# Two-block transformer: hybrid mixer, memory attention, gated feed-forward, convolution, differential attention

A Trainium2 kernel in raw Bass, and a series of changes to it. Each change is traced through the code, then its result is given.

The kernel keeps the 256 rows of `X` in SBUF and sends each projection through `chunk`, with weights loaded into `RAW` and split into high and low parts `WHI` and `WLO` for TensorE. Each engine has a `Queue`: an instruction waits on tokens of the form (semaphore, count), and a signalled instruction or a DMA returns a new token. Independent work such as transposes, filters and normalisation is held as Python closures in the deque `bg`, taken from its left end while projections are emitted. Buffers from offset `AR` upwards are reused by successive stages, so a writer has to wait on tokens that cover the earlier readers of those bytes. PSUM banks are handed out in rings by `take`, and `b.read` records the last reader of a bank.

## The inputs

The reference program's inputs, by name, type and shape:

~~~text
x: float32 [1, 256, 2048]
mem: float32 [1, 256, 2048]
norm_g: float32 [1, 3, 2048]
w_in: float32 [1, 2048, 5152]
gla_gk_w: float32 [1, 2, 16, 256]
gla_gk_b: float32 [1, 2, 256]
gla_norm_g: float32 [1, 128]
hy_conv_w: float32 [1, 3, 1536]
hy_ffn_w1: float32 [1, 33, 64]
hy_ffn_b1: float32 [1, 64]
hy_ffn_w2: float32 [1, 64, 64]
hy_ffn_b2: float32 [1, 64]
hy_ffn_w3: float32 [1, 64, 2048]
hy_sin_freq: float32 [1, 64]
hy_decay: float32 [1, 2, 2, 512]
hy_skip: float32 [1, 2, 512]
sc_conv_w: float32 [1, 3, 512]
grp_norm_g: float32 [1, 3, 512]
w_out: float32 [1, 2048, 2048]
mem_norm_g: float32 [2048]
w_xq: float32 [1, 2048, 2048]
w_xkv: float32 [1, 2048, 4096]
w_xo: float32 [1, 2048, 2048]
w_gate_up: float32 [1, 2048, 11264]
w_down: float32 [1, 5632, 2048]
final_norm_g: float32 [2048]
a_norm_g_2: float32 [1, 2048]
a_w_in_2: float32 [1, 2048, 6144]
a_dw_w_2: float32 [1, 31, 2048]
a_dw_b_2: float32 [1, 2048]
a_ln_g_2: float32 [1, 2048]
a_ln_b_2: float32 [1, 2048]
a_w_out_2: float32 [1, 2048, 2048]
kv_norm_g_2: float32 [2048]
w_kv_2: float32 [2048, 4096]
k_norm_g_2: float32 [128]
b_norm_g_2: float32 [1, 2048]
b_w_in_2: float32 [1, 2048, 4096]
b_q_norm_g_2: float32 [1, 128]
b_lambda_2: float32 [1, 4, 128]
b_subln_g_2: float32 [1, 256]
b_w_out_2: float32 [1, 2048, 2048]
~~~

## The kernel

This version passes the check below. Parts that the changes do not touch are left out, as marked.

~~~python
import math
from collections import deque
import numpy as np
import concourse.bass as bass
from concourse import mybir
F32 = mybir.dt.float32
F32R = mybir.dt.float32r
U32 = mybir.dt.uint32
AF = mybir.ActivationFunctionType
AL = mybir.AluOpType
AX = mybir.AxisListType
P = 128
T = 256
D = 2048
EPS = 1e-6
KB = 1024
DFF = 5632
CW = 31
LAM_INIT = 0.8 - 0.6 * math.exp(-0.3)
GAINS = [
    ("norm", "norm_g", 48, 0, 0), ("mem", "mem_norm_g", 16, 0, 48), ("anorm", "a_norm_g_2", 16, 0, 64),
    ("kvn", "kv_norm_g_2", 16, 0, 80), ("bn", "b_norm_g_2", 16, 0, 96), ("lng", "a_ln_g_2", 16, 0, 112),
# ... lines 23 to 26 left out
HYV = [("hy_ffn_b1", 53), ("hy_ffn_b2", 54), ("hy_sin_freq", 55)]
NGRP = 6
class Queue:
    def __init__(self, sem):
        self.sem, self.count, self.seen, self.todo = sem, 0, {}, []
    def wait(self, *after):
        for sem, value in flat(after):
            if self.seen.get(id(sem), 0) < value:
                self.seen[id(sem)] = value
                self.todo.append(lambda e, s=sem, v=value: e.wait_ge(s, v))
    def __call__(self, build, *after, signal=True):
        self.wait(*after)
        if not signal:
# ... lines 40 to 43 left out
        return self.sem, self.count
    def dma(self, line, out, in_, *after):
        self.wait(*after)
        line[1] += 16
        self.todo.append(lambda e: e.dma_start(out, in_).then_inc(line[0], 16))
        return line[0], line[1]
    def run(self, eng):
# ... lines 51 to 59 left out
    def __init__(self, ap):
        self.ap, self.read = ap, None
def build_program(nc, I, C, out, upto=99, dbg=None):
    base = (nc.sbuf_base + 31) // 32 * 32
    def at(name, kb, shape, dt=F32):
        return nc.alloc_sbuf_tensor_at(name, [P] + shape, dt, offset=base + int(kb * KB))
    sems = {}
    def sem(name):
        sems[name] = nc.alloc_semaphore(name)
        return sems[name]
    pe, act, dve, pool, sp = (Queue(sem(f"s_{n}")) for n in ("pe", "act", "dve", "pool", "sp"))
    X = at("X", 0, [2, D])
    Ahi, Alo = at("Ahi", 16, [16, T], F32R), at("Alo", 32, [16, T], F32R)
    RAW = at("RAW", 48, [4, 2048])
    WHI, WLO = at("WHI", 80, [4, 1024], F32R), at("WLO", 96, [4, 1024], F32R)
    IDN = at("IDN", 112, [128])
    ONE = at("ONE", 112.5, [128])
    GC = at("GC", 113, [NGRP, 128])
    TMP = at("TMP", 116, [1024])
    ST = at("ST", 120, [256])
    MSK = at("MSK", 121, [256])
    AR = 122
    banks = [nc.alloc_psum_tensor(f"ps{i}", [P, 512], F32) for i in range(8)]
# ... lines 83 to 85 left out
    def take(ring):
        b = ring.popleft()
        ring.append(b)
        return b
    def copy_a(o, i, *after, scale=1.0, func=AF.Copy, bias=None, acc=None):
        kw = {} if bias is None else {"bias": bias}
        if acc is not None:
            kw["accum_out"] = acc
        return act(lambda e: e.activation(o, i, func, scale=scale, **kw), *after)
    def copy_v(o, i, *after):
        return dve(lambda e: e.tensor_copy(o, i), *after)
    def tt(o, a, b, op, *after, q=None):
        return (q or dve)(lambda e: e.tensor_tensor(o, a, b, op), *after)
    def ts(o, a, s1, op0, s2, op1, *after, q=None):
        if op1 is None:
            return (q or dve)(lambda e: e.tensor_scalar(o, a, s1, None, op0), *after)
        return (q or dve)(lambda e: e.tensor_scalar(o, a, s1, s2, op0, op1), *after)
    def stt(o, a, s, b, op0, op1, *after):
        return dve(lambda e: e.scalar_tensor_tensor(out=o, in0=a, scalar=s, in1=b, op0=op0, op1=op1), *after)
    def mm(o, l, r, start, stop, *after, signal=False):
        return pe(lambda e: e.matmul(o, l, r, start=start, stop=stop, skip_group_check=True), *after, signal=signal)
    def tr(o, i, *after, signal=False, n=P):
        return pe(lambda e: e.transpose(o, i, IDN[0:n, 0:n]), *after, signal=signal)
    def f(ap):
        return ap.bitcast(F32)
    def line(name):
        return [sem(name), 0]
    l_id, l_g, l_c = line("d_id"), line("d_g"), line("d_c")
    GRAW = at("GRAW", AR + 66, [NGRP, 128])
    sp.dma(l_id, IDN[:, :], C["ident"])
    t_id = sp.dma(l_id, GRAW[0:48, 0, :], I["norm_g"].flatten().rearrange("(r c) -> r c", c=128))
    t_x = {}
    def load_x(q):
        s = slice(q * 512, (q + 1) * 512)
        l_q = line(f"d_x{q}")
        for t in range(2):
            t_x[q] = sp.dma(l_q, X[:, t, s], I["x"][0, t * P:(t + 1) * P, s])
    load_x(0)
    z0 = pool(lambda e: e.memset(GRAW[:, 1:6, :], 0.0))
    t_one = pool(lambda e: e.memset(ONE[:, :], 1.0))
    t_half = pool(lambda e: e.memset(ST[:, 0:8], -0.5))
    HALF = ST[:, 0:8]
    def load_gains():
        for name, src, n, g, r in GAINS[1:]:
            a = I[src]
            while len(a.shape) > 1:
                a = a.flatten()
            pool.dma(l_g, GRAW[r:r + n, g, :], a.rearrange("(r c) -> r c", c=128), z0)
        for src, r in HYV:
            pool.dma(l_g, GRAW[r:r + 1, 1, 0:64], I[src])
        dw = I["a_dw_w_2"].flatten().rearrange("(r c) -> r c", c=128)
        for g in range(4):
            n = min(128, CW * 16 - g * 128)
            t = pool.dma(l_g, GRAW[0:n, 2 + g, :], dw[g * 128:g * 128 + n, :])
        return t
    t_g = load_gains()
    t_msk = pool.dma(line("d_msk"), MSK[:, :], C["masks"])
    b = take(pa)
    t = tr(b.ap[:, 0:48], GRAW[0:48, 0, :], t_id, signal=True, n=48)
    b.read = t_gn = copy_v(GC[:, 0, 0:48], b.ap[:, 0:48], t)
    t_late = {}
    def turn_gains():
        for g0 in (0, 3):
            b = take(pa)
            for g in range(g0, g0 + 3):
                t = tr(b.ap[:, (g - g0) * 128:(g - g0 + 1) * 128], GRAW[:, g, :], t_id, t_g, z0, b.read, signal=g == g0 + 2)
            if g0 == 0:
                copy_v(GC[:, 0, 48:128], b.ap[:, 48:128], t)
                b.read = copy_v(GC[:, 1:3, :], b.ap[:, 128:384].rearrange("p (g c) -> p g c", c=128), t)
            else:
                b.read = t_late["gc"] = copy_v(GC[:, 3:6, :], b.ap[:, 0:384].rearrange("p (g c) -> p g c", c=128), t)
                t_gc.append(b.read)
    where = {name: (g, r) for name, _, _, g, r in GAINS}
    def gain(name, k=0):
        g, r = where[name]
        return GC[:, g, r + k:r + k + 1]
    def tap(j, kt):
        r = j * 16 + kt
        return GC[:, 2 + r // 128, r % 128:r % 128 + 1]
    chunks = []
    def plan(name, c0, w, r0=0, kt=16, n=1, order=None):
        W = I[name]
        W = W[0] if len(W.shape) == 3 else W
# ... lines 169 to 191 left out
    for W, c0, w, r0, kt, order in chunks:
        per = 4 if w == 512 else 16
        for k in order:
            src = W[r0 + k * P:r0 + (k + per) * P, c0:c0 + w].rearrange("(k p) c -> p k c", p=P)
            ks = 2 if w == 512 else 16
            for h in range(per // ks):
                halves.append((len(pieces), h * ks * w, ks, w))
            pieces.append((src, per, w))
    lines = [line(f"d_w{i}") for i in range(4)]
    landed, taken, hi_at, lo_at, used = {}, {}, {}, {}, {}
    state = {"dma": 0, "split": 0, "half": 0, "chunk": 0, "pool": False, "rate": 1, "due": 0}
    def load_piece():
        n = state["dma"]
        if n >= len(pieces):
            return
        state["dma"] += 1
        src, per, w = pieces[n]
        dst = RAW[:, n % 4, 0:per * w].rearrange("p (k c) -> p k c", c=w)
        landed[n] = sp.dma(lines[n % 4], dst, src, taken.get(n - 4))
    for q in range(4):
        load_piece()
        if q < 3:
            load_x(q + 1)
    def split_half():
        h = state["split"]
        if h >= len(halves):
            return
        state["split"] += 1
        n, o, ks, w = halves[h]
        raw = RAW[:, n % 4, o:o + ks * w]
        hi, lo = WHI[:, h % 4, 0:ks * w], WLO[:, h % 4, 0:ks * w]
        hi_at[h] = copy_a(hi, raw, landed[n], used.get(h - 4))
        on_pool = state["pool"] and h % state["pool"] == 0
        lo_at[h] = tt(lo, raw, f(hi), AL.subtract, landed[n], hi_at[h], used.get(h - 4), q=pool if on_pool else dve)
        if h + 1 == len(halves) or halves[h + 1][0] != n:
            taken[n] = [lo_at[j] for j in range(h, max(h - 8, -1), -1) if halves[j][0] == n]
            load_piece()
    bg = deque()
    def chunk(xT, ready, consume):
        _, _, w, _, kt, order = chunks[state["chunk"]]
        state["chunk"] += 1
        xhi, xlo = xT
        pair = take(gemm_banks)
        k = 0
# ... lines 236 to 267 left out
    def drain():
        while bg:
            bg.popleft()()
    stat = [8]
    def cols(n):
        if stat[0] + n > 256:
            stat[0] = 8
        stat[0] += n
        return ST[:, stat[0] - n:stat[0]]
    def rstd(ss, width, after):
        n = ss.shape[-1]
        r = cols(n)
        t = ts(r, ss, 1.0 / width, AL.mult, EPS, AL.add, after, q=pool)
        return r, pool(lambda e: e.tensor_tensor(r, r, HALF[:, 0:n], AL.pow), t, t_half)
    def squares(src, junk, ready, free=None):
        ss = cols(2)
        toks = [copy_a(junk[:, t, :], src[:, t, :], ready, free, func=AF.Square, acc=ss[:, t:t + 1]) for t in range(2)]
        r, t = rstd(ss, D, toks)
        return r, t, toks
    def squares_later(src, junk, ready, free=None):
        ss, r, tr_, toks = cols(2), cols(2), [], []
        def go(t):
            toks.append(copy_a(junk[:, t, :], src[:, t, :], ready, free, func=AF.Square, acc=ss[:, t:t + 1]))
            if t == 1:
                u = ts(r, ss, 1.0 / D, AL.mult, EPS, AL.add, toks, q=pool)
                tr_.append(pool(lambda e: e.tensor_tensor(r, r, HALF[:, 0:2], AL.pow), u, t_half))
        return r, tr_, toks, [lambda: go(0), lambda: go(1)]
    def to_T(src, dst, kts, g, ready, free=None, tag=None):
        hi, lo = dst
        done = {}
        for k0 in range(kts[0], kts[1], 2):
            b = take(pa)
            for k in (k0, k0 + 1):
                for t in range(2):
                    o = (k - k0) * T + t * P
                    last = tr(b.ap[:, o:o + P], src(t, k), t_id, ready, b.read, signal=(k > k0 and t == 1))
            if g is None:
                o, i = hi[:, k0:k0 + 2, :], b.ap[:, :].rearrange("p (k c) -> p k c", c=T)
                th = copy_a(o, i, last, free)
                tl = tt(lo[:, k0:k0 + 2, :], i, f(o), AL.subtract, last, th, free)
                done[k0] = done[k0 + 1] = [th, tl]
            else:
                i = [b.ap[:, j * T:(j + 1) * T] for j in range(2)]
                th = [copy_a(hi[:, k0 + j, :], i[j], last, free, t_late.get("gc"), t_gn, scale=g(k0 + j)) for j in range(2)]
                for j in range(2):
                    k = k0 + j
                    done[k] = stt(lo[:, k, :], i[j], g(k), f(hi[:, k, :]), AL.mult, AL.subtract, last, th, free)
            b.read = [done[k0], done[k0 + 1]]
        return done
    def nat(buf):
        return lambda t, k: buf[:, t, k * P:(k + 1) * P]
    A = (Ahi, Alo)
    def add_x(i, xready, S=None):
        def consume(ps, t):
            c = slice(i * 512, (i + 1) * 512)
            r = [tt(X[:, h, c], ps[h], X[:, h, c], AL.add, t, xready) for h in range(2)]
            if S is None:
                return r
            if i == 0:
                S["ss"] = cols(8)
            q = [copy_a(ps[h], X[:, h, c], r[h], func=AF.Square, acc=S["ss"][:, 4 * h + i:4 * h + i + 1]) for h in range(2)]
            if "dst" in S:
                for k in (4 * i, 4 * i + 2):
                    bg.append(lambda k=k: S["T"].update(to_T(nat(X), S["dst"], (k, k + 2), S["gain"], r, S["free"])))
            if i == 3:
                ss = cols(2)
                a = dve(lambda e: e.tensor_reduce(ss, S["ss"].rearrange("p (h c) -> p h c", c=4), AX.X, AL.add), q)
                S["r"], S["rt"] = rstd(ss, D, a)
            return q
        return consume
    dumps = []
    l_dbg = line("d_dbg") if dbg else None
    def dump(name, ap, *after):
        if dbg and name in dbg:
            dumps.append(sp.dma(l_dbg, dbg[name], ap, *after))
            for q in (pe, act, dve, pool, sp):
                q.wait(dumps[-1])
    MIX = at("MIX", AR, [2, D])
    HS = at("HS", AR + 16, [2, 5, 512])
    FD = at("FD", AR + 36, [2, 512])
    FC = at("FC", AR + 40, [2, 512])
    IDF = at("IDF", AR + 44, [4, T])
    CC = at("CC", AR + 48, [2, 128])
    ALT = at("ALT", AR + 49, [2, 128])
    HX = at("HX", AR + 50, [2, 2, 512])
    U = at("U", AR + 58, [2, 512])
    UP = at("UP", AR + 62, [2, 512])
    UN = at("UN", AR + 66, [2, 512])
    CWB = at("CWB", AR + 70, [3, 512])
    Y = at("Y", AR + 76, [4, 512])
    hT = {}
    def x_T(k):
        return lambda: hT.update(to_T(nat(X), A, (k, k + 2), lambda k: gain("norm", k), t_x[k // 4]))
    x_T(0)()
    x_T(2)()
    bg.extend(x_T(k) for k in range(4, 16, 2))
    r1, tr1, mix_free, steps = squares_later(X, MIX, [t_x[q] for q in range(4)])
    bg.extend(steps)
    bg.append(turn_gains)
    t_gc = []
    LP, LAM = at("LP", AR + 60, [4, 128]), at("LAM", AR + 84.5, [8])
    lam = cols(4)
    t_lam = pool.dma(line("d_lp"), LP[0:1, :, :], I["b_lambda_2"], landed[1])
    t_lp = []
    def find_lambda():
        u = tt(LP[0:1, 0:4:2, :], LP[0:1, 0:4:2, :], LP[0:1, 1:4:2, :], AL.mult, t_lam)
        t_lp.append(dve(lambda e: e.tensor_reduce(lam[0:1, 0:2], LP[0:1, 0:4:2, :], AX.X, AL.add), u))
        u = copy_a(lam[0:1, 0:2], lam[0:1, 0:2], t_lp, func=AF.Exp)
        u = tt(lam[0:1, 2:3], lam[0:1, 0:1], lam[0:1, 1:2], AL.subtract, u)
        t_late["lam1"] = ts(lam[0:1, 3:4], lam[0:1, 2:3], LAM_INIT, AL.add, None, None, u)
    def spread_lambda():
        b = take(pa)
        t = mm(b.ap[:, 0:1], ONE[0:1, :], lam[0:1, 3:4], True, True, t_late["lam1"], t_one, b.read, signal=True)
        b.read = t_late["lam"] = ts(LAM[:, 0:1], b.ap[:, 0:1], -1.0, AL.mult, None, None, t)
    for o, c in ((FD, "fd"), (FC, "fc"), (IDF, "idf"), (CC, "cc"), (ALT, "alt")):
        t_c = pool.dma(l_c, o[:, :, :], C[c], landed[2])
    l_f, l_dec, l_sk = line("d_f"), line("d_dec"), line("d_sk")
    W1 = at("W1", AR + 50, [64])
    W2 = at("W2", AR + 50.25, [64])
    FT = at("FT", AR + 50.5, [T])
    S1 = at("S1", AR + 51.5, [T])
    S2 = at("S2", AR + 52.5, [T])
    S3 = at("S3", AR + 53.5, [T])
    W3 = at("W3", AR + 26, [2048])
    DEC = at("DEC", AR + 58, [1024])
    WIN = at("WIN", AR + 62, [1024])
    HF = at("HF", AR + 66, [2, 1024])
    ED = at("ED", AR + 74, [2, 1024])
    t_f = pool.dma(l_f, W1[0:33, :], I["hy_ffn_w1"][0])
    t_f = pool.dma(l_f, W2[0:64, :], I["hy_ffn_w2"][0])
    t_f = pool.dma(l_f, FT[0:33, :], C["feats"])
    t_w3 = pool.dma(line("d_hw3"), W3[0:64, :], I["hy_ffn_w3"][0])
    HB1, HB2, HFQ = (GC[0:64, 1, r:r + 1] for r in (53, 54, 55))
    MAGIC = 12582912.0
# ... lines 402 to 404 left out
    def sine(ps, bias, o, after):
# ... lines 406 to 411 left out
        return copy_a(o, o, a, func=AF.Sin)
    def filt1():
        b = take(pa)
        t = mm(b.ap[0:64, 0:T], W1[0:33, :], FT[0:33, :], True, True, t_f, b.read, signal=True)
        f_state["h1"] = b.read = sine(b.ap[0:64, 0:T], HB1, S1[0:64, :], t)
    def filt2():
        b = take(pa)
        t = mm(b.ap[0:64, 0:T], W2[0:64, :], S1[0:64, :], True, True, f_state["h1"], b.read, signal=True)
# ... lines 420 to 449 left out
    def filt4(o, j):
        def go():
            b = take(pa)
            for t in range(2):
                if j < 4:
                    lhs = FD[:, t, j * 128:(j + 1) * 128]
                else:
                    lhs = FD4[:, t, :]
                rhs = ED[:, t, 512:1024] if j in (2, 3) else ED[:, t, 0:512]
                if j == 2:
                    lhs = FD2[:, t, :]
                last = mm(b.ap[:, :], lhs, rhs, t == 0, t == 1, f_state["ed"], t_c, t_l, b.read, signal=t == 1)
            b.read = copy_a(HS[:, o, j, :], b.ap[:, :], last, mix_free)
            f_state["free"] = [last]
            f_state[o, j] = b.read
        return go
    FD2 = at("FD2", AR + 54.5, [2, 128])
    FD4 = at("FD4", AR + 55.5, [2, 128])
    l_fd = line("d_fd")
    pool.dma(l_fd, FD2[:, :, :], C["fd2"])
    t_l = pool.dma(l_fd, FD4[:, :, :], C["fd4"])
    bg.extend([filt1, find_lambda, spread_lambda, filt2, lambda: None, lambda: None])
    for o in range(2):
        bg.extend([filt3(o), lambda: None])
        bg.extend(filt4(o, j) for j in range(5))
    l_u, l_cw = line("d_u"), line("d_cw")
    m = {"conv": None, "edge": None}
    def shift(ready):
        e0 = dve(lambda e: e.memset(UP[0:1, 0, :], 0.0), m["conv"], m["filt"])
        e1 = dve(lambda e: e.memset(UN[:, 1, :], 0.0), m["conv"], m["filt"])
        pool.dma(l_u, UP[1:P, :, :], U[0:P - 1, :, :], ready, m["conv"], m["filt"])
        pool.dma(l_u, UP[0:1, 1, :], U[P - 1:P, 0, :])
        pool.dma(l_u, UN[0:P - 1, 0, :], U[1:P, 0, :], e1)
        pool.dma(l_u, UN[P - 1:P, 0, :], U[0:1, 1, :])
        return e0, pool.dma(l_u, UN[0:P - 1, 1, :], U[1:P, 1, :])
    def short(dst, edges, ready, w_ready):
        e0, tu = edges
        def wb(j):
            return CWB[:, j, :].unsqueeze(1).to_broadcast([P, 2, 512])
        a = tt(dst, U[:, :, :], wb(1), AL.mult, ready, w_ready)
        b = tt(UP[:, :, :], UP[:, :, :], wb(0), AL.mult, tu, w_ready, e0)
        c = tt(UN[:, :, :], UN[:, :, :], wb(2), AL.mult, tu, w_ready)
        a = tt(dst, dst, UP[:, :, :], AL.add, a, b)
        a = tt(dst, dst, UN[:, :, :], AL.add, a, c)
        m["conv"] = a
        return a
    def load_cw(src, c0):
        w = src[0, :, c0:c0 + 512].partition_broadcast(P)
        return pool.dma(l_cw, CWB[:, :, :], w, m["conv"], m["filt"])
    def mixslice(i):
        return MIX[:, :, i * 512:(i + 1) * 512]
    def hy_consume(i):
        def consume(ps, t):
            while "done" not in f_state:
                bg.popleft()()
            m["filt"] = m["filt"] or f_state["done"]
            dst = mixslice(2) if i == 0 else HX[:, i - 1, :, :]
            w_ready = load_cw(I["hy_conv_w"], i * 512)
            reads = [copy_a(U[:, h, :], ps[h], t, m["conv"], m["filt"], scale=r1[:, h:h + 1]) for h in range(2)]
            edges = shift(reads)
            def later():
                m["hy", i] = short(dst, edges, reads, w_ready)
            bg.extend([lambda: None, later])
            return reads
        return consume
    m["filt"] = None
    def finish_filters():
        f_state["done"] = [f_state[1, 4], f_state["free"]]
    bg.append(finish_filters)
    def group_norm(buf, k, ready):
        ss = cols(2)
        toks = [copy_a(TMP[:, h * 512:(h + 1) * 512], buf[:, h, :], ready, m.get("tmp"), func=AF.Square, acc=ss[:, h:h + 1])
                for h in range(2)]
        r, t = rstd(ss, 512, toks)
        m["tmp"] = toks
        m["g", k] = [ts(buf[:, h, :], buf[:, h, :], r[:, h:h + 1], AL.mult, None, None, t, toks) for h in range(2)]
    def long_conv(src, o, gate, ready, key):
        s = {}
        def spectrum(a):
            def go():
                br, bi = (take(pa), take(pa)) if a == 0 else (take(pb), take(pb))
                for b, j in ((br, a), (bi, 2 + a)):
                    for t in range(2):
                        last = mm(b.ap[:, :], FD[:, t, j * 128:(j + 1) * 128], src[:, t, :], t == 0, t == 1, t_c,
                                  m[ready], b.read, signal=t == 1)
                    s["z", j] = last
                re, im, sw = HS[:, o, a, :], HS[:, o, 2 + a, :], HS[:, o, 4 if a == 0 else 1, :]
                yr, yi = Y[:, a, :], Y[:, 2 + a, :]
                t0, t1 = TMP[:, 0:512], TMP[:, 512:1024]
                zr, zi, fr = s["z", a], s["z", 2 + a], m.get("tmp")
                p = tt(yr, br.ap[:, :], re, AL.mult, zr, f_state["done"], m.get("yfree"))
                q = tt(t0, bi.ap[:, :], im, AL.mult, zi, fr)
                p2 = tt(yi, br.ap[:, :], im, AL.mult, zr, m.get("yfree"))
                q2 = tt(t1, bi.ap[:, :], sw, AL.mult, zi, fr)
                x1 = tt(yr, yr, t0, AL.subtract, p, q)
                x2 = tt(yi, yi, t1, AL.add, p2, q2)
                br.read = bi.read = [p2, q2]
                m["tmp"] = [x1, x2]
                s["y", a] = [x1, x2]
            return go
        def back(t):
            def go():
                b = take(pb)
                for j in range(4):
                    last = mm(b.ap[:, :], IDF[:, j, t * P:(t + 1) * P], Y[:, j, :], j == 0, j == 3, s["y", 0], s["y", 1],
                              b.read, signal=j == 3)
                m["yfree"] = last
                b.read = tt(src[:, t, :], b.ap[:, :], gate[:, t, :], AL.mult, last, m[key + "g"])
                s["o", t] = b.read
                if t == 1:
                    m[key] = [s["o", 0], s["o", 1]]
            return go
        return [spectrum(0), spectrum(1), lambda: None, lambda: None, back(0), back(1), lambda: None]
    xT = hT
    def gla_g(ps, t):
        while not tr1:
            bg.popleft()()
        m["silu"] = [copy_a(MIX[:, h, 0:512], ps[h], t, mix_free, tr1, func=AF.Silu, scale=r1[:, h:h + 1]) for h in range(2)]
        return m["silu"]
    def sc_b(ps, t):
        m["scb"] = [copy_a(MIX[:, h, 1536:2048], ps[h], t, mix_free, tr1, scale=r1[:, h:h + 1]) for h in range(2)]
        return m["scb"]
    chunk(A, xT, gla_g)
    chunk(A, xT, sc_b)
    for i in range(3):
        chunk(A, xT, hy_consume(i))
    def start_hyena():
        m["h0g"], m["h1g"] = m["hy", 1], m["hy", 2]
# ... lines 578 to 583 left out
    def sc_c(ps, t):
        m["scc"] = [copy_a(U[:, h, :], ps[h], t, m["conv"], scale=r1[:, h:h + 1]) for h in range(2)]
        return m["scc"]
    def sc_h(ps, t):
# ... lines 588 to 599 left out
    FU = at("FU", AR + 36, [2, 512])
# ... lines 601 to 603 left out
            def go():
                if g == 0:
                    m["fy"] = [take(pb), take(pb)]
                    m["fyfree"] = [b.read for b in m["fy"]]
                b = take(pa)
                for s in range(2):
                    last = mm(b.ap[:, :], FU[:, s, g * 128:(g + 1) * 128], FC[:, s, :], s == 0, s == 1, r, t_c, b.read,
                              signal=s == 1)
                buf = (g % 2) * 512
                b.read = c = copy_v(TMP[:, buf:buf + 512], b.ap[:, :], last, m.get("tmp") if g == 0 else m.get(("fb", g % 2)))
                for s in range(2):
                    o = m["fy"][s].ap[:, g * 128:(g + 1) * 128]
                    mm(o, TMP[:, buf + s * P:buf + (s + 1) * P], CC[:, 0, :], True, False, c, m["fyfree"])
                    last2 = mm(o, TMP[:, buf + T + s * P:buf + T + (s + 1) * P], CC[:, 1, :], False, True, signal=s == 1)
                m["fb", g % 2] = last2
                if g == 0:
                    m["fb", 1] = m.get("tmp")
                if g == 3:
                    m["tmp"] = last2
                if g == 3:
                    c = [copy_a(MIX[:, s, 512:1024], m["fy"][s].ap[:, :], last2, m["scd"]) for s in range(2)]
                    for s in range(2):
                        m["fy"][s].read = c[s]
                    group_norm(mixslice(1), 1, c)
# ... lines 628 to 630 left out
    QK = at("QK", AR + 58, [2, 512])
    QT, KT_ = at("QT", AR + 62, [2, T]), at("KTg", AR + 64, [2, T])
    LR = at("LR", AR + 66, [2, 32])
    LRT = at("LRT", AR + 66.5, [2, T])
    GKW = at("GKW", AR + 68.5, [2, T])
    RST = at("RST", AR + 70.5, [512])
    BB = at("BB", AR + 72.5, [512])
    LG = at("LG", AR + 74.5, [512])
    VV = at("VV", AR + 50, [2, 512])
    SF, SB = at("SF", AR + 54, [2, 3, 128]), at("SB", AR + 76.5, [2, 3, 128])
    SCF, SCB = at("SCF", AR + 79.5, [512]), at("SCB", AR + 81.5, [512])
    DK = at("DK", AR + 83.5, [2, 2, 4])
    QS, KS = [at(f"QS{d}", AR + 16 + d * 10, [512]) for d in range(2)], [at(f"KS{d}", AR + 18 + d * 10, [512]) for d in range(2)]
    QE, KD = [at(f"QE{d}", AR + 20 + d * 10, [512]) for d in range(2)], [at(f"KD{d}", AR + 22 + d * 10, [512]) for d in range(2)]
    KN = [at(f"KN{d}", AR + 24 + d * 10, [512]) for d in range(2)]
    def ch(ap):
        return ap.rearrange("p (n c) -> p n c", c=64)
# ... lines 648 to 708 left out
    def decays(d):
        ref, end = (32, 63) if d == 0 else (31, 0)
        B = ch(BB[:, :])
        s, fr = g_["b", d], g_["free"]
        X1, X2 = QS[d], KS[d]
        def spread(j):
            return B[:, :, j:j + 1].to_broadcast([P, 8, 64])
# ... lines 716 to 765 left out
    def gla_states(d):
        S = SF if d == 0 else SB
# ... lines 768 to 790 left out
    def gla_out(s):
# ... lines 792 to 817 left out
        g_["sq", s] = t2
        r, t3 = rstd(ss, 128, t2)
        rb = r.unsqueeze(2).to_broadcast([P, 4, 128])
        b.read = tt(sq.rearrange("p (h c) -> p h c", c=128), b.ap[:, :].rearrange("p (h c) -> p h c", c=128), rb,
                    AL.mult, t3, last)
        g_["o", s] = tt(MIX[:, s, 0:512], MIX[:, s, 0:512], sq, AL.mult, b.read, m["silu"])
        if s == 1:
            m["g", 0] = m["tmp"] = [g_["o", 0], g_["o", 1]]
    bg.append(lambda: gla_out(0))
    bg.append(lambda: gla_out(1))
    w_in_done = chunk(A, xT, fnet)
    if dbg:
        drain()
        dump("mix", MIX[:, :, :], [m["g", k] for k in range(4)])
    def mixgain(k):
        return gain("gla") if k < 4 else gain("grp", k - 4)
    xT = {}
    def mix_T(k):
        return lambda: xT.update(to_T(nat(MIX), A, (k, k + 2), mixgain, m["g", k // 4], w_in_done))
    mix_T(8)()
    mix_T(10)()
    bg.extend(mix_T(k) for k in (12, 14, 0, 2, 4, 6))
    Bhi, Blo = at("Bhi", AR, [16, T], F32R), at("Blo", AR + 16, [16, T], F32R)
    B = (Bhi, Blo)
    XK, XV = at("XK", AR + 32, [16, T]), at("XV", AR + 48, [2, D])
    XM, QX = at("XM", AR + 64, [2, D]), at("QX", AR + 64, [16, T])
    NT = at("NT", AR + 80, [2, 512])
    MEM = at("MEM", AR + 32, [2, D])
    a_ = {}
    def mem_load():
        l_m = line("d_m")
        mixer_done = a_["free"] = [xT[k] for k in range(16)]
        for t in range(2):
            a_["m"] = pool.dma(l_m, MEM[:, t, :], I["mem"][0, t * P:(t + 1) * P, :], mixer_done)
    def mem_stats():
        a_["rm"], a_["rmt"], a_["sq"] = squares(MEM, XM, a_["m"], a_["free"])
    memT = {}
    def mem_T(k):
        return lambda: memT.update(to_T(nat(MEM), B, (k, k + 2), lambda k: gain("mem", k), a_["m"], a_["free"]))
    S2_ = {}
    bg.append(mem_load)
    bg.extend([lambda: None] * 6 + [mem_stats])
    bg.extend(mem_T(k) for k in range(0, 16, 2))
    for i in range(4):
        if i == 0:
            state["rate"] = 2
        w_done = chunk(A, xT, add_x(i, [t_x[3], mix_free], S2_))
        state["rate"] = 1
    x_ready = S2_["rt"]
    dump("x1", X[:, :, :], x_ready)
    def nat_T(ps, t, dst, k0, rs, rt, free):
        r = [copy_a(NT[:, h, :], ps[h], t, a_.get("nt"), rt, scale=rs[:, h:h + 1]) for h in range(2)]
        def later():
            last = None
            for q in range(2):
                b = take(pa)
# ... lines 874 to 882 left out
    def xk_free():
        return [memT[k] for k in range(16)] + [a_["sq"]]
    hT = {}
    def x_T(k):
        return lambda: hT.update(to_T(nat(X), A, (k, k + 2), lambda k: gain("norm", 16 + k), x_ready, w_done))
    bg.extend(x_T(k) for k in range(0, 16, 2))
# ... lines 889 to 896 left out
    SC = 512 ** -0.5
    EX, PT = TMP[:, 0:512], TMP[:, 512:1024]
# ... lines 899 to 928 left out
            def go():
                b = take(pb)
                for j in range(2):
                    jj = 2 * q + j
                    for mt in range(2):
                        last = mm(b.ap[:, j * T:(j + 1) * T], XV[:, mt, h * 512 + jj * P:h * 512 + (jj + 1) * P],
                                  PT[:, mt * T:(mt + 1) * T], mt == 0, mt == 1, s["pT"], a_["v"], b.read,
                                  signal=(j == 1 and mt == 1))
                k0 = 4 * h + 2 * q
                i = b.ap[:, :].rearrange("p (k c) -> p k c", c=T)
                o = Bhi[:, k0:k0 + 2, :]
                th = copy_a(o, i, last, kv_done)
                tl = tt(Blo[:, k0:k0 + 2, :], i, f(o), AL.subtract, last, th, kv_done)
                b.read = a_["oT"][k0] = a_["oT"][k0 + 1] = [th, tl]
                a_["pt"] = last
# ... lines 944 to 957 left out
    GT, AC = at("GT", AR + 48, [2, 512]), at("AC", AR + 52, [2, 512])
    XF = at("XF", AR + 64, [2, D])
    FA = at("FA", AR + 84, [16])
    t_fa = tt(FA[:, :], GC[:, 1, 56:72], GC[:, 0, 64:80], AL.mult, t_gc, q_done)
    s_ = {"down": xo_done, "ac": None, "gt": None}
    FG = at("FG", AR + 56, [D])
    t_fg = pool.dma(line("d_fg"), FG[:, :], I["final_norm_g"].partition_broadcast(P), xo_done, S3_["rt"])
    for a, b_ in ((0, 6), (6, 11)):
        ffT = {}
        for i in range(a, b_):
# ... lines 968 to 971 left out
            def up(ps, t, i=i, a=a, ffT=ffT):
# ... lines 973 to 975 left out
                def later():
                    k0 = 4 * (i - a)
                    d = to_T(lambda t, k: AC[:, t, (k - k0) * P:(k - k0 + 1) * P], (Fhi, Flo), (k0, k0 + 4), None, r,
                             s_["down"])
                    ffT.update(d)
                    s_["ac"] = [d[k0], d[k0 + 2]]
                bg.append(later)
                return r
            gu_done = chunk(A, hT, gate)
            gu_done = chunk(A, hT, up)
        if a == 6:
            hT = {}
            S4_ = {"dst": A, "gain": lambda k: FA[:, k:k + 1], "free": [gu_done, t_fa], "T": hT}
        for i in range(4):
            s_["down"] = chunk((Fhi, Flo), ffT, add_x(i, x_ready, S4_ if a == 6 else None))
        x_ready = (dve.sem, dve.count)
    x_ready = S4_["rt"]
    dump("x3", X[:, :, :], x_ready)
    x1 = []
    def scale_x(t):
        x1.append(stt(X[:, t, :], X[:, t, :], S4_["r"][:, t:t + 1], FG[:, :], AL.mult, AL.mult, x_ready, t_fg,
                      [hT[k] for k in range(16)]))
    ra, tra, n_, steps = squares_later(X, XF, x1)
    bg.extend([lambda: scale_x(0), lambda: scale_x(1)] + steps)
    bg.append(lambda: tra.append(tt(ra, ra, S4_["r"], AL.mult, tra)))
    dump("x4", X[:, :, :], x1, n_)
    PAD = CW - 1
    YT = at("YT", AR, [16, T + PAD])
    CV = at("CV", AR + 18, [16, T])
    ZT = at("ZT", AR + 34, [16, T])
    TA, TB = at("TA", AR + 50, [2, 512]), at("TB", AR + 54, [2, 512])
    MU, RS = at("MU", AR + 58, [T]), at("RS", AR + 59, [T])
    SQ = at("SQ", AR + 60, [4, T])
    SUM, SSQ = at("SUM", AR + 80, [2, T])[:, :, :], at("SSQ", AR + 82, [2, T])[:, :, :]
    Chi, Clo = at("Chi", AR, [16, T], F32R), at("Clo", AR + 64, [16, T], F32R)
    c_ = {"tb": x1, "ta": [x1, s_["ac"], s_["gt"]], "n": 0}
    LAG = 2
    ZP = 4
    ZM = 1
    AM = 1
    RZ = 1.2
    RT = 1.0
    zpad = dve(lambda e: e.memset(YT[:, :, 0:PAD], 0.0), s_["down"])
    state["pool"] = 1
    def conv(kt, j0, j1):
        def go():
            for j in range(j0, j1):
                for k in (kt, kt + 1):
                    if j == 0:
                        c_["acc", k] = copy_a(CV[:, k, :], YT[:, k, 0:T], c_["y", k], zpad, t_gc, s_["down"],
                                              func=AF.Identity, scale=tap(0, k), bias=gain("dwb", k))
                    else:
                        c_["acc", k] = stt(CV[:, k, :], YT[:, k, j:j + T], tap(j, k), CV[:, k, :], AL.mult, AL.add,
                                           c_["acc", k])
# ... lines 1030 to 1050 left out
        def go():
            conv(kt, j0, j1)()
            n = c_["n"]
            if j1 == CW:
                later_on.append((n + LAG, total(kt // 2)))
                if kt == 10:
                    later_on.append((n + LAG + 2, provisional))
                    for m_ in range(8):
                        later_on.extend((n + LAG + 3 + m_, square(m_ - s, s)) for s in (2, 1, 0) if 0 <= m_ - s < 6)
                if kt > 10:
                    later_on.extend((n + LAG + (3 if kt == 12 else 0) + s, square(kt // 2, s)) for s in range(3))
            step()
        return go
    def total(q):
        def go():
            a = SUM if q > 1 else CV[:, 0:2, :]
            if q > 0:
                c_["sum"] = tt(SUM, a, CV[:, 2 * q:2 * q + 2, :], AL.add, [c_["acc", k] for k in range(2 * q + 2)],
                               c_.get("sum"), c_.get("mu"), n_, q=pool)
# ... lines 1070 to 1081 left out
        def go():
            if s == 0:
                c_["d", q] = tt(d, CV[:, 2 * q:2 * q + 2, :], MU[:, :].unsqueeze(1).to_broadcast([P, 2, T]), AL.subtract,
                                c_["mu"], c_["acc", 2 * q], c_["acc", 2 * q + 1], c_["ssq", q - 2] if q > 1 else n_, q=pool)
            if s == 1:
                c_["d2", q] = copy_a(d, d, c_["d", q], func=AF.Square)
            if s == 2 and q == 0:
                c_["ssq", q] = pool(lambda e: e.tensor_copy(SSQ, d), c_["d2", q], n_)
            if s == 2 and q > 0:
                c_["ssq", q] = tt(SSQ, SSQ, d, AL.add, c_["d2", q], c_["ssq", q - 1], q=pool)
        return go
    def deviation():
# ... lines 1094 to 1099 left out
        def variance():
            b = c_["vb"]
            d = tt(SQ[:, 0, :], RS[:, :], MU[:, :], AL.subtract, c_["m"], c_["mu"], c_["ssq", 6])
            d2 = tt(SQ[:, 0, :], SQ[:, 0, :], SQ[:, 0, :], AL.mult, d)
            c_["mean"] = copy_v(MU[:, :], RS[:, :], d, c_["m"], c_["ssq", 7])
            v = stt(SQ[:, 1, :], b.ap[:, 0:T], 1.0 / D, SQ[:, 0, :], AL.mult, AL.subtract, c_["vt"], d2)
            b.read = v
            c_["v"] = ts(SQ[:, 1, :], SQ[:, 1, :], 0.0, AL.max, EPS, AL.add, v)
        def root():
            c_["root"] = copy_a(RS[:, :], SQ[:, 1, :], c_["v"], c_["mean"], func=AF.Sqrt)
        def refine():
            y = dve(lambda e: e.reciprocal(RS[:, :], RS[:, :]), c_["root"])
            t = tt(SQ[:, 0, :], RS[:, :], RS[:, :], AL.mult, y)
            t = tt(SQ[:, 0, :], SQ[:, 0, :], SQ[:, 1, :], AL.mult, t)
            t = ts(SQ[:, 0, :], SQ[:, 0, :], -0.5, AL.mult, 1.5, AL.add, t)
            c_["rs"] = tt(RS[:, :], RS[:, :], SQ[:, 0, :], AL.mult, t)
        return [moments, variance, root, refine]
    for i in range(4):
        def ca(ps, t):
            while len(tra) < 2:
                bg.popleft()()
            c_["a"] = [copy_a(TA[:, h, :], ps[h], t, c_["ta"], tra, scale=ra[:, h:h + 1]) for h in range(2)]
            return c_["a"]
        def cb(ps, t, i=i):
            r = [copy_a(TB[:, h, :], ps[h], t, c_["tb"], func=AF.Sigmoid, scale=ra[:, h:h + 1]) for h in range(2)]
            y = [tt(TB[:, h, :], TB[:, h, :], TA[:, h, :], AL.mult, r[h], c_["a"], q=pool) for h in range(2)]
            c_["ta"] = y
            while len(bg) < 2:
                bg.append(lambda: None)
            bg.insert(2, nat_T2(YT, 4 * i, y, "y", PAD, s_["down"]))
            for kt in (4 * i, 4 * i + 2):
                bg.extend(piece(kt, j, min(j + 4, CW)) for j in range(0, CW, 4))
            return r
        chunk(A, hT, ca)
        state["rate"] = RT
        chunk(A, hT, cb)
    def zc(i):
        def consume(ps, t):
            r = [copy_a(TB[:, h, :], ps[h], t, c_["tb"], func=AF.Silu, scale=ra[:, h:h + 1]) for h in range(2)]
            bg.insert(min(1, len(bg)), nat_T2(ZT, 4 * i, r, "z", 0, s_["down"]))
            return r
# ... lines 1141 to 1143 left out
        def go():
            if 0 <= n - 4 < 8:
                k = 2 * (n - 4)
                s = slice(k, k + 2)
                yT[k] = yT[k + 1] = tt(Clo[:, s, :], CV[:, s, :], f(Chi[:, s, :]), AL.subtract, c_["w", k], c_["th", k], n_)
            if 0 <= n - 3 < 8:
                k = 2 * (n - 3)
                s = slice(k, k + 2)
                c_["th", k] = copy_a(Chi[:, s, :], CV[:, s, :], c_["w", k], [c_["acc", kt] for kt in range(16)])
            if 0 <= n - 2 < 8:
                k = 2 * (n - 2)
                s = slice(k, k + 2)
                c_["w", k] = tt(CV[:, s, :], CV[:, s, :], ZT[:, s, :], AL.mult, c_["s", k], c_["s", k + 1], c_["z", k])
            if 0 <= n - 1 < 8:
                for k in (2 * n - 2, 2 * n - 1):
                    c_["s", k] = copy_a(CV[:, k, :], CV[:, k, :], c_["n", n - 1], func=AF.Silu, scale=gain("lng", k),
                                        bias=gain("lnb", k))
            if n < 8:
                s = slice(2 * n, 2 * n + 2)
                t = tt(CV[:, s, :], CV[:, s, :], MU[:, :].unsqueeze(1).to_broadcast([P, 2, T]), AL.subtract, c_["mean"])
                c_["n", n] = tt(CV[:, s, :], CV[:, s, :], RS[:, :].unsqueeze(1).to_broadcast([P, 2, T]), AL.mult,
                                c_["rs"], t)
# ... lines 1166 to 1184 left out
    XD = at("XD", AR + 64, [2, D])
    Dhi, Dlo = at("Dhi", AR, [16, T], F32R), at("Dlo", AR + 16, [16, T], F32R)
    DKT, DV = at("DKT", AR + 32, [16, T]), at("DV", AR + 48, [2, D])
    ND = at("ND", AR + 80, [2, 512])
    DQT, DZ = at("DQT", 16, [16, T]), at("DZ", 32, [2, D])
# ... lines 1190 to 1237 left out
    SM, PD, PDT = TMP[:, 0:512], TMP[:, 512:768], TMP[:, 768:1024]
# ... lines 1239 to 1288 left out
        def go():
            s = slice(h * T, (h + 1) * T)
            g = [tt(XD[:, t, s], XD[:, t, s], DZ[:, t, s], AL.mult, d_["o", h, t], d_["z", h // 2][t]) for t in range(2)]
            d_["g", h] = g
        return go
    def out_T(h):
        def go():
            oT.update(to_T(nat(XD), (Ohi, Olo), (2 * h, 2 * h + 2), lambda k: sg[:, k % 2:k % 2 + 1], [d_["g", h], t_sg],
                           d_["o", h, 1]))
        return go
# ... lines 1299 to 1319 left out
    for i in range(4):
# ... lines 1321 to 1327 left out
        chunk((Ohi, Olo), oT, fin)
    sp.wait(d_["out"])
    if dumps:
        sp.wait(dumps[-1])
    with nc.Block() as block:
        block.sync(lambda e: sp.run(e))
# ... lines 1334 to 1375 left out
    def tiles(a):
        return a.reshape(-1, P, a.shape[1]).transpose(1, 0, 2)
# ... lines 1378 to 1380 left out
_INS = ["x", "mem", "norm_g", "w_in", "gla_gk_w", "gla_gk_b", "gla_norm_g", "hy_conv_w", "hy_ffn_w1", "hy_ffn_b1",
# ... lines 1382 to 1385 left out
def kernel(**inputs):
# ... lines 1387 to 1392 left out
    for name in _INS:
        a = _np.ascontiguousarray(inputs[name])
        arrays[f"in_{name}"] = a
        I[name] = nc.dram_tensor(f"in_{name}", a.shape, _mybir.dt.from_np(a.dtype), kind="ExternalInput").ap()
    for name, a in constants().items():
        arrays[f"c_{name}"] = a
        C[name] = nc.dram_tensor(f"c_{name}", a.shape, _mybir.dt.from_np(a.dtype), kind="ExternalInput").ap()
    out = nc.dram_tensor("out_dram", (1, T, D), F32, kind="ExternalOutput").ap()
# ... lines 1401 to 1404 left out
~~~

## The check

Each version is built for the chip and then run in the instruction-level simulator with its race detector on. The run must end, and the outputs must be finite and agree with the reference within bounds. A version can fail by a data race (a PSUM bank conflict among them), a semaphore race, a deadlock, NaN or inf, wrong values, a read of memory that it has not written, or a refusal by the build. The simulator fills memory that was never written with NaN and refuses most reads of bytes that still belong to an earlier tile.

## Change 1, to the kernel above

This one passes the check and is taken as given; a later change starts from it.

~~~diff
--- before.py
+++ after.py
@@ -359,28 +359,25 @@
     def x_T(k):
         return lambda: hT.update(to_T(nat(X), A, (k, k + 2), lambda k: gain("norm", k), t_x[k // 4]))
     x_T(0)()
-    x_T(2)()
-    bg.extend(x_T(k) for k in range(4, 16, 2))
+    bg.extend(x_T(k) for k in range(2, 16, 2))
     r1, tr1, mix_free, steps = squares_later(X, MIX, [t_x[q] for q in range(4)])
     bg.extend(steps)
     bg.append(turn_gains)
     t_gc = []
     LP, LAM = at("LP", AR + 60, [4, 128]), at("LAM", AR + 84.5, [8])
     lam = cols(4)
-    t_lam = pool.dma(line("d_lp"), LP[0:1, :, :], I["b_lambda_2"], landed[1])
-    t_lp = []
-    def find_lambda():
-        u = tt(LP[0:1, 0:4:2, :], LP[0:1, 0:4:2, :], LP[0:1, 1:4:2, :], AL.mult, t_lam)
-        t_lp.append(dve(lambda e: e.tensor_reduce(lam[0:1, 0:2], LP[0:1, 0:4:2, :], AX.X, AL.add), u))
-        u = copy_a(lam[0:1, 0:2], lam[0:1, 0:2], t_lp, func=AF.Exp)
-        u = tt(lam[0:1, 2:3], lam[0:1, 0:1], lam[0:1, 1:2], AL.subtract, u)
-        t_late["lam1"] = ts(lam[0:1, 3:4], lam[0:1, 2:3], LAM_INIT, AL.add, None, None, u)
+    t = pool.dma(line("d_lp"), LP[0:1, :, :], I["b_lambda_2"])
+    t = tt(LP[0:1, 0:4:2, :], LP[0:1, 0:4:2, :], LP[0:1, 1:4:2, :], AL.mult, t)
+    t_lp = t = dve(lambda e: e.tensor_reduce(lam[0:1, 0:2], LP[0:1, 0:4:2, :], AX.X, AL.add), t)
+    t = copy_a(lam[0:1, 0:2], lam[0:1, 0:2], t, func=AF.Exp)
+    t = tt(lam[0:1, 2:3], lam[0:1, 0:1], lam[0:1, 1:2], AL.subtract, t)
+    t_lam1 = ts(lam[0:1, 3:4], lam[0:1, 2:3], LAM_INIT, AL.add, None, None, t)
     def spread_lambda():
         b = take(pa)
-        t = mm(b.ap[:, 0:1], ONE[0:1, :], lam[0:1, 3:4], True, True, t_late["lam1"], t_one, b.read, signal=True)
+        t = mm(b.ap[:, 0:1], ONE[0:1, :], lam[0:1, 3:4], True, True, t_lam1, t_one, b.read, signal=True)
         b.read = t_late["lam"] = ts(LAM[:, 0:1], b.ap[:, 0:1], -1.0, AL.mult, None, None, t)
     for o, c in ((FD, "fd"), (FC, "fc"), (IDF, "idf"), (CC, "cc"), (ALT, "alt")):
-        t_c = pool.dma(l_c, o[:, :, :], C[c], landed[2])
+        t_c = pool.dma(l_c, o[:, :, :], C[c])
     l_f, l_dec, l_sk = line("d_f"), line("d_dec"), line("d_sk")
     W1 = at("W1", AR + 50, [64])
     W2 = at("W2", AR + 50.25, [64])
@@ -468,7 +465,7 @@
     l_fd = line("d_fd")
     pool.dma(l_fd, FD2[:, :, :], C["fd2"])
     t_l = pool.dma(l_fd, FD4[:, :, :], C["fd4"])
-    bg.extend([filt1, find_lambda, spread_lambda, filt2, lambda: None, lambda: None])
+    bg.extend([filt1, lambda: None, spread_lambda, filt2, lambda: None, lambda: None])
     for o in range(2):
         bg.extend([filt3(o), lambda: None])
         bg.extend(filt4(o, j) for j in range(5))
@@ -834,9 +831,9 @@
     xT = {}
     def mix_T(k):
         return lambda: xT.update(to_T(nat(MIX), A, (k, k + 2), mixgain, m["g", k // 4], w_in_done))
-    mix_T(8)()
-    mix_T(10)()
-    bg.extend(mix_T(k) for k in (12, 14, 0, 2, 4, 6))
+    for k in (8, 10, 12, 14):
+        mix_T(k)()
+    bg.extend(mix_T(k) for k in (0, 2, 4, 6))
     Bhi, Blo = at("Bhi", AR, [16, T], F32R), at("Blo", AR + 16, [16, T], F32R)
     B = (Bhi, Blo)
     XK, XV = at("XK", AR + 32, [16, T]), at("XV", AR + 48, [2, D])
@@ -856,7 +853,7 @@
         return lambda: memT.update(to_T(nat(MEM), B, (k, k + 2), lambda k: gain("mem", k), a_["m"], a_["free"]))
     S2_ = {}
     bg.append(mem_load)
-    bg.extend([lambda: None] * 6 + [mem_stats])
+    bg.extend([lambda: None] * 3 + [mem_stats])
     bg.extend(mem_T(k) for k in range(0, 16, 2))
     for i in range(4):
         if i == 0:
~~~

## Change 2, on top of change 1

~~~diff
--- before.py
+++ after.py
@@ -988,13 +988,12 @@
         x_ready = (dve.sem, dve.count)
     x_ready = S4_["rt"]
     dump("x3", X[:, :, :], x_ready)
-    x1 = []
-    def scale_x(t):
-        x1.append(stt(X[:, t, :], X[:, t, :], S4_["r"][:, t:t + 1], FG[:, :], AL.mult, AL.mult, x_ready, t_fg,
-                      [hT[k] for k in range(16)]))
-    ra, tra, n_, steps = squares_later(X, XF, x1)
-    bg.extend([lambda: scale_x(0), lambda: scale_x(1)] + steps)
-    bg.append(lambda: tra.append(tt(ra, ra, S4_["r"], AL.mult, tra)))
+    while bg:
+        bg.popleft()()
+    xT3 = [hT[k] for k in range(16)]
+    x1 = [stt(X[:, t, :], X[:, t, :], S4_["r"][:, t:t + 1], FG[:, :], AL.mult, AL.mult, x_ready, t_fg, xT3) for t in range(2)]
+    ra, tra, n_ = squares(X, XF, x1)
+    tra = tt(ra, ra, S4_["r"], AL.mult, tra)
     dump("x4", X[:, :, :], x1, n_)
     PAD = CW - 1
     YT = at("YT", AR, [16, T + PAD])
@@ -1113,8 +1112,6 @@
         return [moments, variance, root, refine]
     for i in range(4):
         def ca(ps, t):
-            while len(tra) < 2:
-                bg.popleft()()
             c_["a"] = [copy_a(TA[:, h, :], ps[h], t, c_["ta"], tra, scale=ra[:, h:h + 1]) for h in range(2)]
             return c_["a"]
         def cb(ps, t, i=i):
~~~

The change drains `bg` after the last down projection, then emits the scaling of `X`, its squares and the update of `ra` directly, without `squares_later` and the guard loop in `ca`. Two things are to be checked: whether `hT` holds all sixteen tokens and they cover every transpose reading `X` before `stt` overwrites it, and whether every reader of `ra` waits on the final `tra`, now a single token.

In the last down projection `add_x` appends one closure for each `k in (4 * i, 4 * i + 2)`. Over `i` from 0 to 3 that is eight closures, and each `to_T` call returns the keys `k` and `k + 1`. `while bg` runs those that the projections have not yet taken, so `hT` holds keys 0 to 15 when `xT3` is built. Each `done[k]` is an `stt` that waits on `last`, the signalled fourth transpose of its pair. The Trainium skill's TensorE page states that matmuls complete in program order, so `last` covers the three transposes before it. Both `stt` calls that scale `X` wait on `xT3`, after every one of those reads.

`squares` returns the token of `pow` on the pool queue. The `tt` that multiplies `ra` by `S4_["r"]` waits on it, and its own DVE token becomes `tra`. `ca` looks `tra` up when called and passes it to `copy_a`, so ScalarE's list gets that wait. The activations of `cb` and `zc` also read `ra`, and they stand later in the same in-order list, behind the wait.

Verdict: it passes the check.

Result: the version passed the check.

## Change 3, to the kernel above

~~~diff
--- before.py
+++ after.py
@@ -991,13 +991,12 @@
         x_ready = (dve.sem, dve.count)
     x_ready = S4_["rt"]
     dump("x3", X[:, :, :], x_ready)
-    x1 = []
-    def scale_x(t):
-        x1.append(stt(X[:, t, :], X[:, t, :], S4_["r"][:, t:t + 1], FG[:, :], AL.mult, AL.mult, x_ready, t_fg,
-                      [hT[k] for k in range(16)]))
-    ra, tra, n_, steps = squares_later(X, XF, x1)
-    bg.extend([lambda: scale_x(0), lambda: scale_x(1)] + steps)
-    bg.append(lambda: tra.append(tt(ra, ra, S4_["r"], AL.mult, tra)))
+    while bg:
+        bg.popleft()()
+    xT3 = [hT[k] for k in range(16)]
+    x1 = [stt(X[:, t, :], X[:, t, :], S4_["r"][:, t:t + 1], FG[:, :], AL.mult, AL.mult, x_ready, t_fg, xT3) for t in range(2)]
+    ra, tra, n_ = squares(X, XF, x1)
+    tra = tt(ra, ra, S4_["r"], AL.mult, tra)
     dump("x4", X[:, :, :], x1, n_)
     PAD = CW - 1
     YT = at("YT", AR, [16, T + PAD])
@@ -1116,8 +1115,6 @@
         return [moments, variance, root, refine]
     for i in range(4):
         def ca(ps, t):
-            while len(tra) < 2:
-                bg.popleft()()
             c_["a"] = [copy_a(TA[:, h, :], ps[h], t, c_["ta"], tra, scale=ra[:, h:h + 1]) for h in range(2)]
             return c_["a"]
         def cb(ps, t, i=i):
~~~

The change empties `bg` before the final normalisation, replaces `scale_x` and `squares_later` with immediate `stt` and `squares` calls, and removes the loop in `ca` that waited for `tra`. Two things are to be checked: whether every closure left in `bg` can run at that point with its tokens already recorded, and whether `XF` is written only after the last reader of the bytes it shares.

`bg` is popped from the left, so older closures run first, and those of the eight from the last down projection that are still queued run at the end. Each of these holds `r`, two DVE tokens bound in its own `consume` call, and `S["free"]`, the list `[gu_done, t_fa]`. Both were assigned before the closure was appended, as were `A` and the `FA` column read by `S["gain"]`. Every wait therefore names a count whose instruction is already emitted, and the drain leaves `hT` with 8 x 2 = 16 keys for `xT3`. `tra` is a finished token before `ca` exists, so its loop has nothing left to supply.

`XF` takes 16 KB from `AR + 64` to `AR + 80`, the bytes of `XM` and `QX`. `squares` writes it after `x1`, and `x1` waits on `x_ready`, which is `S4_["rt"]`. That token lies behind `tensor_reduce`, the squares `q`, the additions into `X`, and `t`, the token given with the last down-projection sums. Earlier matmuls reading these bytes have completed by then. The later writer `Clo` waits on `n_`, the tokens of both squares.

Verdict: it passes the check.

Result: the version passed the check.

## Change 4, on top of change 2

~~~diff
--- before.py
+++ after.py
@@ -110,17 +110,11 @@
         return ap.bitcast(F32)
     def line(name):
         return [sem(name), 0]
-    l_id, l_g, l_c = line("d_id"), line("d_g"), line("d_c")
+    l_id, l_g, l_x, l_c, l_n = line("d_id"), line("d_g"), line("d_x"), line("d_c"), line("d_n")
     GRAW = at("GRAW", AR + 66, [NGRP, 128])
     sp.dma(l_id, IDN[:, :], C["ident"])
     t_id = sp.dma(l_id, GRAW[0:48, 0, :], I["norm_g"].flatten().rearrange("(r c) -> r c", c=128))
-    t_x = {}
-    def load_x(q):
-        s = slice(q * 512, (q + 1) * 512)
-        l_q = line(f"d_x{q}")
-        for t in range(2):
-            t_x[q] = sp.dma(l_q, X[:, t, s], I["x"][0, t * P:(t + 1) * P, s])
-    load_x(0)
+    t_x = [sp.dma(l_x, X[:, t, :], I["x"][0, t * P:(t + 1) * P, :]) for t in range(2)][-1]
     z0 = pool(lambda e: e.memset(GRAW[:, 1:6, :], 0.0))
     t_one = pool(lambda e: e.memset(ONE[:, :], 1.0))
     t_half = pool(lambda e: e.memset(ST[:, 0:8], -0.5))
@@ -154,7 +148,6 @@
                 b.read = copy_v(GC[:, 1:3, :], b.ap[:, 128:384].rearrange("p (g c) -> p g c", c=128), t)
             else:
                 b.read = t_late["gc"] = copy_v(GC[:, 3:6, :], b.ap[:, 0:384].rearrange("p (g c) -> p g c", c=128), t)
-                t_gc.append(b.read)
     where = {name: (g, r) for name, _, _, g, r in GAINS}
     def gain(name, k=0):
         g, r = where[name]
@@ -208,10 +201,8 @@
         src, per, w = pieces[n]
         dst = RAW[:, n % 4, 0:per * w].rearrange("p (k c) -> p k c", c=w)
         landed[n] = sp.dma(lines[n % 4], dst, src, taken.get(n - 4))
-    for q in range(4):
+    for _ in range(4):
         load_piece()
-        if q < 3:
-            load_x(q + 1)
     def split_half():
         h = state["split"]
         if h >= len(halves):
@@ -284,14 +275,6 @@
         toks = [copy_a(junk[:, t, :], src[:, t, :], ready, free, func=AF.Square, acc=ss[:, t:t + 1]) for t in range(2)]
         r, t = rstd(ss, D, toks)
         return r, t, toks
-    def squares_later(src, junk, ready, free=None):
-        ss, r, tr_, toks = cols(2), cols(2), [], []
-        def go(t):
-            toks.append(copy_a(junk[:, t, :], src[:, t, :], ready, free, func=AF.Square, acc=ss[:, t:t + 1]))
-            if t == 1:
-                u = ts(r, ss, 1.0 / D, AL.mult, EPS, AL.add, toks, q=pool)
-                tr_.append(pool(lambda e: e.tensor_tensor(r, r, HALF[:, 0:2], AL.pow), u, t_half))
-        return r, tr_, toks, [lambda: go(0), lambda: go(1)]
     def to_T(src, dst, kts, g, ready, free=None, tag=None):
         hi, lo = dst
         done = {}
@@ -355,15 +338,10 @@
     UN = at("UN", AR + 66, [2, 512])
     CWB = at("CWB", AR + 70, [3, 512])
     Y = at("Y", AR + 76, [4, 512])
-    hT = {}
-    def x_T(k):
-        return lambda: hT.update(to_T(nat(X), A, (k, k + 2), lambda k: gain("norm", k), t_x[k // 4]))
-    x_T(0)()
-    bg.extend(x_T(k) for k in range(2, 16, 2))
-    r1, tr1, mix_free, steps = squares_later(X, MIX, [t_x[q] for q in range(4)])
-    bg.extend(steps)
-    bg.append(turn_gains)
-    t_gc = []
+    hT = to_T(nat(X), A, (0, 16), lambda k: gain("norm", k), t_x)
+    r1, tr1, mix_free = squares(X, MIX, t_x)
+    turn_gains()
+    t_gc = t_late["gc"]
     LP, LAM = at("LP", AR + 60, [4, 128]), at("LAM", AR + 84.5, [8])
     lam = cols(4)
     t = pool.dma(line("d_lp"), LP[0:1, :, :], I["b_lambda_2"])
@@ -858,7 +836,7 @@
     for i in range(4):
         if i == 0:
             state["rate"] = 2
-        w_done = chunk(A, xT, add_x(i, [t_x[3], mix_free], S2_))
+        w_done = chunk(A, xT, add_x(i, [t_x, mix_free], S2_))
         state["rate"] = 1
     x_ready = S2_["rt"]
     dump("x1", X[:, :, :], x_ready)
~~~

The change loads `X` with two full-width DMAs on one semaphore and emits its transposes, squares and `turn_gains` immediately, making `t_x`, `tr1` and `t_gc` plain tokens. Two things are to be checked: whether every remaining use of `t_x`, `tr1` and `t_gc` is right for a token in place of a container, and whether `f_state["done"]` is set with the shorter `bg` before `hy_consume` reads it.

`dma` adds 16 to `line[1]` on each call, so the second load on `l_x` returns the count 32. The Trainium skill's DMA page says only the full count means that all data has landed, and 32 is the full count of both loads. `to_T` and `squares` take this token as `ready`, and `add_x` gets it in `[t_x, mix_free]`. `tr1` is the two-element tuple of `pow`, so `while not tr1` ends at once and `copy_a` in `gla_g` waits on it. `t_gc` is the DVE copy into `GC[:, 3:6, :]`, emitted after the other copies of `turn_gains`; `t_fa` and `conv` pass it as a wait. The copies after the early transposes read gains in `GC[:, 0, 0:48]`, covered by `t_gn`.

`bg` now starts with 6 entries from `filt1` on, then 2 x 7 filter entries, then `finish_filters`: 21 in all. `hy_consume` keeps `while "done" not in f_state`, which pops until `finish_filters` has run. The closure of `filt4(1, 4)` stands directly ahead of it and has recorded `f_state[1, 4]` and `f_state["free"]`.

Verdict: it passes the check.

Result: the version passed the check.
